# A change to a kernel

A Trainium2 kernel in Tile. Each change is traced through the code before it is run; then its result is given, and at the end why.

## The inputs

From the reference program:

~~~python
D_MODEL = 1024
BATCH = 1
SEQ = 512
DEPTH = 2
HEAD_DIM = 64
N_GROUP_HEADS = 4
GROUP_WIDTH = N_GROUP_HEADS * HEAD_DIM
MIX_WIDTH = 4 * GROUP_WIDTH
MLA_Q_RANK = 256
MLA_KV_RANK = 128
MLA_NOPE = 64
MLA_ROPE = 32
MLA_V = 64
SWA_KV_HEADS = 2
SWA_WINDOW = 128
IDX_HEADS = 8
IDX_DIM = 32
DSA_TOPK = 256
FOX_HEADS = 4
D_FF = 4 * D_MODEL
ROPE_THETA = 10000.0
Q_BLOCK = 128
EPS = 1e-6
IN_SPLITS = (
    MLA_Q_RANK, MLA_KV_RANK, MLA_ROPE,
    GROUP_WIDTH, SWA_KV_HEADS * HEAD_DIM, SWA_KV_HEADS * HEAD_DIM,
    GROUP_WIDTH, GROUP_WIDTH, GROUP_WIDTH, IDX_HEADS * IDX_DIM, IDX_DIM, IDX_HEADS,
    GROUP_WIDTH, GROUP_WIDTH, GROUP_WIDTH, FOX_HEADS,
)
IN_WIDTH = sum(IN_SPLITS)
DEPTH_2 = 1
HEADS_PER_GROUP = 8
ATTN_GROUPS = ((128, 1), (512, 4), (2048, 16))
N_GROUPS = len(ATTN_GROUPS)
N_ATTN_HEADS = N_GROUPS * HEADS_PER_GROUP
ATTN_WIDTH = HEADS_PER_GROUP * HEAD_DIM
QKV_WIDTH = N_GROUPS * 3 * ATTN_WIDTH
BLOCK = 128
POOL_WINDOWS = (2, 4, 8, 16)
def setup_inputs(seed=0):
    out = dict(first_inputs(seed))
    for name, value in second_inputs(seed + 1).items():
        if name != "x":
            out[name + "_2"] = value
    return out
def setup_inputs(seed=0):
    import zlib
    import numpy as np
    out = dict(_drawn_inputs(seed))
    spreads = {}
    factors = {'mla_q_norm': 8.0,
     'mla_kv_norm': 6.039,
     'swa_sinks': 8.0,
     'fox_b_f': 2.867,
     'norm_g_2': 3.683,
     'b_ada_2': 8.0,
     'pool_scale_2': 3.308}
    for name, (base, spread) in spreads.items():
        noise = np.random.default_rng([zlib.crc32(name.encode()), seed]).standard_normal(out[name].shape)
        drawn = base * np.exp(spread * noise) if base else spread * noise
        out[name] = __import__('jax').numpy.asarray(drawn.astype(out[name].dtype))
    for name, factor in factors.items():
        out[name] = (out[name] * factor).astype(out[name].dtype)
    return out
~~~

## The kernel

This version passes the check below. Parts that the changes do not touch are left out, as marked.

~~~python
import math
from contextlib import ExitStack
import numpy as np
import concourse.bass as bass
import concourse.tile as tile
from concourse import mybir
from concourse._compat import with_exitstack
from concourse.masks import make_identity
F32 = mybir.dt.float32
F32R = mybir.dt.float32r
AF = mybir.ActivationFunctionType
ALU = mybir.AluOpType
PSUM = bass.MemoryType.PSUM
DRAM = bass.MemoryType.DRAM
P = 128
S = 512
NB = S // P
D = 1024
KD = D // P
DFF = 4096
HALF = 512
NEG = -1.0e30
TAKEN = -3.0e38
# ... lines 24 to 32 stand in the diff
FULL = ((0,), (1, 3), (2,))
BAND = ((0, 2), (1, 3))
A_Q, A_KV, A_KR = 0, 256, 384
B_Q, B_K, B_V = 416, 672, 800
C_Q, C_K, C_V = 928, 1184, 1440
C_I, C_W = 1696, 1984
D_Q, D_K, D_V, D_F = 1992, 2248, 2504, 2760
IN_W = 2764
I_N = D_Q - C_I
QKV2, Z2, U2, ZP2, GA2, GP2 = 0, 4608, 5120, 5632, 6144, 7168
def f(ap):
    return ap.bitcast(F32)
def halves(ap):
    return ap[:, :HALF], ap[:, HALF:]
class Kern:
    def __init__(self, ctx, tc, t):
# ... lines 49 to 54 left out
        self.hp = E(tc.tile_pool(name="hp", bufs=1))
        self.wp = E(tc.tile_pool(name="wp", bufs=1))
        self.tmp = E(tc.tile_pool(name="tmp", bufs=1))
        self.small = E(tc.tile_pool(name="small", bufs=1))
        self.dram = E(tc.tile_pool(name="dram", bufs=1, space=DRAM))
        self.ps = E(tc.tile_pool(name="ps", bufs=2, space=PSUM))
# ... lines 61 to 64 left out
        self.x = self.xp.tile([P, NB, D], F32, tag="x", name="x")
# ... lines 66 to 69 left out
        self.lo_engine = nc.gpsimd
# ... lines 71 to 78 left out
    def name(self, s):
        self.n += 1
        return f"{s}_{self.n}"
    def psum(self, tag, cols=HALF):
        return self.ps.tile([P, cols], F32, tag=tag, name=self.name(tag), bufs=BANKS[tag])
    def scratch(self):
        return self.tmp.tile([P, D], F32, tag="tmp", name=self.name("tmp"), bufs=TMPS)
    def half(self):
        return self.tmp.tile([P, S], F32, tag="t2", name=self.name("t2"), bufs=HALVES)
    def stat(self, cols=16):
        return self.small.tile([P, 16], F32, tag="st", name=self.name("st"), bufs=11)[:, :cols]
# ... lines 90 to 113 left out
        hi = self.wp.tile([P, 1024], F32R, tag="whi", name=self.name("whi"), bufs=HIS)[:, :m]
# ... lines 115 to 126 left out
    def mm3(self, out, lhsT, rhs, first, last):
        mm = self.nc.tensor.matmul
        mm(out, lhsT[0], rhs[0], start=first, stop=False)
        mm(out, lhsT[0], rhs[1], start=False, stop=False)
        mm(out, lhsT[1], rhs[0], start=False, stop=last)
    def split(self, hi, lo, src, scale=None):
        if scale is None:
            self.nc.scalar.activation(hi, src, AF.Copy)
            self.nc.vector.tensor_tensor(lo, src, f(hi), ALU.subtract)
        else:
            self.nc.scalar.activation(hi, src, AF.Copy, scale=scale)
            self.nc.vector.scalar_tensor_tensor(lo, src, scale, f(hi), ALU.mult, ALU.subtract)
    def token_proj(self, hT, chunks, blk, cols):
        out = self.psum("acc")[:, :cols]
        kts = [(c, k) for c in chunks for k in range(c[0].shape[1])]
        for n, (c, k) in enumerate(kts):
            tok = slice(blk * P, (blk + 1) * P)
            self.mm3(
                out,
                (hT[0][:, n, tok], hT[1][:, n, tok]),
# ... lines 147 to 151 left out
    def feature_proj(self, hT, chunk, at, tag="acc"):
        out = self.psum(tag)
        kt = chunk[0].shape[1]
        for k in range(kt):
            self.mm3(
                out,
                (chunk[0][:, k, at : at + P], chunk[1][:, k, at : at + P]),
# ... lines 159 to 163 left out
    def rstd(self, ss, width):
        v = self.stat(ss.shape[1])
        self.nc.vector.tensor_scalar(v, ss, 1.0 / width, EPS, ALU.mult, ALU.add)
        return self.rsqrt(v)
    def rsqrt(self, v):
        nc = self.nc
        n = v.shape[1]
        y, a = self.stat(n), self.stat(n)
        nc.scalar.activation(a, v, AF.Ln)
        nc.scalar.activation(y, a, AF.Exp, scale=-0.5)
        nc.vector.tensor_tensor(a, y, y, ALU.mult)
        nc.vector.tensor_tensor(a, a, v, ALU.mult)
# ... lines 176 to 181 stand in the diff
        return r
    def new_hT(self):
        return (
            self.hp.tile([P, KD, S], F32R, tag="hTh", name=self.name("hTh")),
            self.hp.tile([P, KD, S], F32R, tag="hTl", name=self.name("hTl")),
        )
    def norm_to_hT(self, g):
# ... lines 189 to 198 stand in the diff
        self.turns += 1
        return self.psum(("tp", "tq", "tp")[self.turns % 3])
    def turn(self, hT, h, b):
        for q in range(2):
            pt = self.turn_bank()
            for k in range(4):
                at = (q * 4 + k) * P
                self.nc.tensor.transpose(pt[:, k * P : (k + 1) * P], h[:, at : at + P], self.ident)
            o = [t[:, q * 4 : q * 4 + 4, b * P : (b + 1) * P] for t in hT]
            self.split(o[0], o[1], pt.rearrange("p (k c) -> p k c", k=4))
    def rope(self, dst, src, tab, b):
        nc = self.nc
        H, d = src.shape[1], src.shape[2]
# ... lines 212 to 216 left out
        nc.vector.tensor_tensor(dst, src, full, ALU.mult)
        nc.vector.tensor_tensor(t[:, :, 0:h], src[:, :, h:d], lo_s, ALU.mult)
        nc.vector.tensor_tensor(t[:, :, h:d], src[:, :, 0:h], hi_s, ALU.mult)
        nc.gpsimd.tensor_tensor(dst, dst, t, ALU.add)
    def seg(self):
        return tuple(
            self.att.tile([P, 4, S], F32R, tag="seg", name=self.name("seg"), bufs=SEGS) for _ in range(2)
        )
    def new_v(self):
        return tuple(
            self.att.tile([P, NB, P], F32R, tag="v", name=self.name("v"), bufs=self.vbufs) for _ in range(2)
        )
# ... lines 229 to 236 stand in the diff
        offs, tot = [], 0
        for k0, n, _ in spans:
            offs.append(tot)
            tot += n
        pb = self.att.tile([P, 1280], F32, tag="p", name=self.name("p"), bufs=PBUFS)
        hd["p"], hd["at"] = pb, offs
        mx, sm, nm, rc = (self.astat() for _ in range(4))
        for i, (k0, n, mask) in enumerate(spans):
            sc = self.psum("sc")[:, :n]
            tok = slice(i * P, (i + 1) * P)
            self.mm3(
                sc, tuple(a[:, tok] for a in hd["q"]), tuple(a[:, k0 : k0 + n] for a in hd["k"]), True, True
# ... lines 249 to 251 left out
            nc.vector.tensor_tensor_reduce(
                out=pb[:, offs[i] : offs[i] + n], in0=sc, in1=mask, scale=1.0, scalar=TAKEN,
                op0=ALU.add, op1=ALU.max, accum_out=mx[:, i : i + 1],
            )
        if hd.get("sink") is not None:
            nc.vector.tensor_scalar(nm, mx, hd["sink"], -1.0, ALU.max, ALU.mult)
        else:
            nc.vector.tensor_scalar(nm, mx, -hd["scale"], None, ALU.mult)
        for i, (k0, n, _) in enumerate(spans):
            s = pb[:, offs[i] : offs[i] + n]
            nc.scalar.activation(
                s, s, AF.Exp, bias=nm[:, i : i + 1], scale=hd["scale"], accum_out=sm[:, i : i + 1]
            )
        if hd.get("sink") is not None:
            es = self.astat()
            nc.scalar.activation(es, nm, AF.Exp, bias=hd["sink"])
            nc.vector.tensor_tensor(sm, sm, es, ALU.add)
        nc.vector.reciprocal(rc, sm)
        for i, (k0, n, _) in enumerate(spans):
            s = pb[:, offs[i] : offs[i] + n]
            nc.scalar.activation(s, s, AF.Copy, scale=rc[:, i : i + 1])
    def new_pt(self):
        return self.att.tile([P, 2, S], F32R, tag="pt", name=self.name("pt"), bufs=self.pts)
    def mixed_pair(self, heads, v, order):
# ... lines 276 to 278 left out
        for x, hd in enumerate(heads):
            self.softmax(hd)
            spans = hd["spans"]
            pv = self.psum("pv")
            nmm = 0
            for group in order:
                pt = self.psum("tp")
                at, cols = 0, []
                for j in group:
                    who = [i for i, (k0, n, _) in enumerate(spans) if k0 <= j * P < k0 + n]
                    cols.append((j, at, who))
                    for i in who:
                        src = hd["at"][i] + j * P - spans[i][0]
                        nc.tensor.transpose(pt[:, at : at + P], hd["p"][:, src : src + P], self.ident)
                        at += P
                th = self.new_pt()
                self.split(th[:, 0, :at], th[:, 1, :at], pt[:, :at])
# ... lines 296 to 316 stand in the diff
                        n == len(mixes) - 1,
                    )
                xs = self.x[:, b, half * HALF : (half + 1) * HALF]
                self.nc.vector.tensor_tensor(xs, out, xs, ALU.add)
    def plan_layer(self, l):
        t, ch = self.t, self.chunk
        w_in = t["w_in"][l]
        plan = []
        def tok(a, z, kt):
            for k in range(0, KD, kt):
                plan.append(ch(w_in[k * P : min(k + kt, KD) * P, a:z]))
        def out(br):
            for half in range(2):
                plan.append(
                    ch(t["w_out"][l, br * 256 : (br + 1) * 256, half * HALF : (half + 1) * HALF])
                )
        for what in ORDER:
            if what == "L":
                tok(A_Q, B_Q, 2)
            elif what == "I":
                tok(C_I, D_Q, 3)
            elif what == "A":
                plan.append(ch(t["mla_w_uq"][l]))
                plan.append(ch(t["mla_w_ukv"][l]))
            elif what in "Z123":
                pass
            elif what == "B":
                for a in (B_Q, B_K):
                    tok(a, a + 256, 4)
            elif what == "C":
                for a in (C_Q, C_K, C_V):
                    tok(a, a + 256, 4)
            elif what == "D":
                for n in range(4):
                    plan.append(ch(w_in[:, D_Q + n * P : D_Q + (n + 1) * P]))
            elif what == "V":
                tok(D_V, IN_W, 3)
            else:
                out("abcd".index(what))
        for c in range(8):
            for n in range(4):
                a = c * HALF + n * P
                plan.append(ch(t["w_up"][l, :, a : a + P]))
                if l == 0 and 4 * c + n in range(4, 28):
                    part, k = divmod(4 * c + n - 4, KD)
# ... lines 362 to 386 left out
    def indexer(self, l, hT):
# ... lines 388 to 390 left out
        acc = self.att.tile([P, 256 + 384 + 512], F32, tag="dsa", name=self.name("dsa"), bufs=1)
# ... lines 392 to 397 left out
        def rotate(b):
            pj = self.token_proj(hT, chunks, b, I_N)
# ... lines 400 to 418 left out
    def index_scores(self, b):
# ... lines 420 to 426 left out
        qst = self.att.tile([P, 8, P], F32R, tag="pt", name=self.name("qst"), bufs=self.pts)
# ... lines 428 to 434 left out
        for h in range(8):
            sc = self.psum("sc")[:, :n]
            nc.tensor.matmul(sc, qst[:, h], kst[:, :n], start=True, stop=True)
            e = self.att.tile([P, S], F32, tag="bias", name=self.name("rel"), bufs=2)[:, :n]
# ... lines 439 to 442 left out
    def lagged(self, first, then):
        last = first(0)
        for b in range(1, NB + 1):
            now = first(b) if b < NB else None
            then(b - 1, last)
            last = now
    def topk(self, b):
        nc = self.nc
        at = self.tc.cur_priority
        self.tc.cur_priority = at + 20000
        a, n = self.dsa[b]
        for _ in range(TOPK // 8):
# ... lines 455 to 459 left out
    def roped(self, hT, ch, sg, at, take=None):
        nc = self.nc
        step = 2 if take else 1
        def rotate(b):
            pj = self.token_proj(hT, ch, b, 256)
# ... lines 465 to 467 left out
            self.rope(rv[:, ::step], pj[:, :n].rearrange("p (h c) -> p h c", c=64), self.rope64, b)
            if take:
                nc.gpsimd.tensor_copy(rv[:, 1::2], rv[:, ::2])
                take(b, pj[:, n:256])
            return r
        def turn(b, r):
            pt = self.psum("tq")[:, :256]
            for c in range(2):
                nc.tensor.transpose(pt[:, c * P : (c + 1) * P], r[:, c * P : (c + 1) * P], self.ident)
            o = [t[:, at : at + 2, b * P : (b + 1) * P] for t in sg]
            self.split(o[0], o[1], pt.rearrange("p (m c) -> p m c", m=2))
        self.lagged(rotate, turn)
    def layer(self, l, hT):
        mixed = {}
        for what in ORDER:
            if what == "L":
                self.latent_inputs(l, hT)
            elif what == "I":
                self.indexer(l, hT)
            elif what in "123":
                self.index_scores(int(what))
                self.topk(int(what))
            elif what == "A":
                self.lat += (self.weights(2),)
                mixed["a"] = [self.latent_pair(0)]
            elif what == "Z":
                mixed["a"].append(self.latent_pair(1))
            elif what == "B":
                mixed["b"] = self.window(l, hT)
            elif what == "C":
                mixed["c"] = self.selected(l, hT)
            elif what == "D":
                mixed["d"] = self.forgetting(l, hT)
# ... lines 501 to 507 stand in the diff
        g = self.half()[:, :384]
        nc.sync.dma_start(g[:, 0:256], t["mla_q_norm"][l].partition_broadcast(P))
        nc.sync.dma_start(g[:, 256:384], t["mla_kv_norm"][l].partition_broadcast(P))
        cT = [self.mix() for _ in range(3)]
        kr = self.att.tile([P, NB, 32], F32, tag="kr", name=self.name("kr"), bufs=1)
        ss = self.stat(2 * NB).rearrange("p (b k) -> p b k", b=NB)
        hs = [self.scratch() for _ in range(2)]
        part = (slice(0, 256), slice(256, 384))
        at = lambda b: hs[b // 2][:, b % 2 * 512 : b % 2 * 512 + 384]
        for b in range(NB):
            pj = self.token_proj(hT, ch, b, 416)
            c = at(b)
            nc.scalar.activation(c, pj[:, 0:384], AF.Copy)
            self.rope(kr[:, b].unsqueeze(1), pj[:, 384:416].unsqueeze(1), self.rope32, b)
            e = self.half()
            for k, cs in enumerate(part):
                nc.scalar.activation(e[:, cs], c[:, cs], AF.Square, accum_out=ss[:, b, k : k + 1])
        nc.vector.tensor_scalar(ss[:, :, 1], ss[:, :, 1], 2.0, None, ALU.mult)
        r = self.rstd(ss.rearrange("p b k -> p (b k)"), 256)
        for b in range(NB):
            c = at(b)
            for k, cs in enumerate(part):
                nc.vector.scalar_tensor_tensor(
                    c[:, cs], c[:, cs], r[:, 2 * b + k : 2 * b + k + 1], g[:, cs], ALU.mult, ALU.mult
# ... lines 532 to 535 left out
            tok = slice(b * P, (b + 1) * P)
            for k in range(3):
                self.split(cT[k][:, 0, tok], cT[k][:, 1, tok], pt[:, k * P : (k + 1) * P])
        self.lat = (cT, kr)
    def latent_pair(self, n):
# ... lines 541 to 544 left out
        def heads(b):
            tok = slice(b * P, (b + 1) * P)
# ... lines 547 to 552 left out
            qk = self.half()[:, :384].rearrange("p (h c) -> p h c", c=96)
            src = pq[:, :192].rearrange("p (h c) -> p h c", c=96)
# ... lines 555 to 561 left out
            src = pk[:, :256].rearrange("p (h c) -> p h c", c=128)
# ... lines 563 to 566 left out
        def turn(b, qk):
            pt = self.psum("tq")
            for c in range(4):
                nc.tensor.transpose(pt[0:96, c * P : (c + 1) * P], qk[:, c], self.ident)
            o = [x[0:96, :, b * P : (b + 1) * P] for x in sg]
            self.split(o[0], o[1], pt[0:96].rearrange("p (m c) -> p m c", m=4))
        self.lagged(heads, turn)
        return self.mixed_pair([dict(
            q=tuple(x[0:96, a] for x in sg), k=tuple(x[0:96, 2 + a] for x in sg), spans=self.full_spans,
            scale=96.0 ** -0.5,
        ) for a in range(2)], v, FULL)
    def two_pairs(self, sg, vs, order, **kw):
        out = []
        for n in range(2):
            heads = []
            for a in range(2):
                rows = slice(a * 64, a * 64 + 64)
# ... lines 584 to 588 left out
    def window(self, l, hT):
# ... lines 590 to 593 left out
        vs = [self.new_v() for _ in range(2)]
# ... lines 595 to 601 left out
        return self.two_pairs(
            sg, vs, BAND, spans=spans, scale=0.125, sink=lambda h: sink[:, h : h + 1]
        )
    def gated_values(self, l, hT):
        nc, t = self.nc, self.t
        ch = self.weights(3)
        vs = [self.new_v() for _ in range(2)]
# ... lines 609 to 612 left out
        for b in range(NB):
            pj = self.token_proj(hT, ch, b, 260)
# ... lines 615 to 620 left out
        nc.scalar.activation(a, a, AF.Exp, scale=-1.0)
# ... lines 622 to 635 left out
    def forgetting(self, l, hT):
        nc = self.nc
        sg = self.seg()
        for n in range(4):
            (c,) = self.weights()
            pj = self.feature_proj(hT, c, 0)
            self.split(sg[0][:, n], sg[1][:, n], pj, 0.125 if n < 2 else None)
        vs, cum, ncum = self.gated
        def spans(hh):
# ... lines 645 to 650 left out
            nrow = self.att.tile([P, S], F32, tag="nrow", name=self.name("nrow"), bufs=1)
            nc.scalar.copy(nrow, pr)
            def bias(i, m):
                o = self.att.tile([P, S], F32, tag="bias", name=self.name("bias"), bufs=2)[:, :m]
                nc.vector.scalar_tensor_tensor(
                    o, nrow[:, :m], cum[:, i, hh : hh + 1], self.causal[:, S - m :], ALU.add, ALU.add
                )
                return o
            return [(0, (i + 1) * P, bias) for i in range(NB)]
        return self.two_pairs(sg, vs, FULL, spans=lambda h: lambda: spans(h), scale=1.0)
    def selected(self, l, hT):
# ... lines 662 to 665 left out
        vs = [self.new_v() for _ in range(2)]
        for b in range(NB):
            pj = self.token_proj(hT, ch, b, 256)
            for n in range(2):
                self.put_v(vs[n], b, pj[:, n * P : (n + 1) * P].rearrange("p (h c) -> p h c", c=64))
        return self.two_pairs(sg, vs, FULL, spans=[(0, n, a) for a, n in self.dsa], scale=0.125)
    def first_tiles(self, hT, chunks):
        outs = [self.psum(("acc", "sc")[n // 2]) for n in range(len(chunks))]
        for half in range(2):
            cs = slice(half * 256, (half + 1) * 256)
            for out, c in zip(outs, chunks):
                for k in range(KD):
                    self.mm3(
                        out[:, cs], (c[0][:, k], c[1][:, k]), (hT[0][:, k, cs], hT[1][:, k, cs]),
                        k == 0, k == KD - 1,
                    )
        return outs
# ... lines 683 to 694 stand in the diff
                    (w,) = self.weights()
                    pj = self.feature_proj(hT, w, 0)
                a = self.fp.tile([P, 2, S], F32R, tag="act", name=self.name("act"), bufs=9)
                r = self.scratch()
                nc.scalar.activation(r[:, :S], pj, AF.Relu)
                nc.scalar.activation(a[:, 0], r[:, :S], AF.Square)
                nc.gpsimd.tensor_tensor(r[:, S:], r[:, :S], r[:, :S], ALU.mult)
                nc.vector.tensor_tensor(a[:, 1], r[:, S:], f(a[:, 0]), ALU.subtract)
                acts.append(a)
                if l == 0 and 4 * c + n in range(4, 28):
                    self.modulation(*divmod(4 * c + n - 4, KD))
            def group(b, half, ws):
                out = self.psum(("acc", "sc")[b % 2])
                tok = slice(b * P, (b + 1) * P)
                for n, a in enumerate(acts):
                    w = ws[n // 2]
                    self.mm3(
                        out, (a[:, 0, tok], a[:, 1, tok]), (w[0][:, n % 2], w[1][:, n % 2]), n == 0, n == 3
                    )
                xs = self.x[:, b, half * HALF : (half + 1) * HALF]
                nc.vector.tensor_tensor(xs, out, xs, ALU.add)
            if c == 7:
                self.lo_engine = nc.gpsimd
# ... lines 718 to 726 left out
    def first(self):
        tc, t = self.tc, self.t
        with ExitStack() as es:
# ... lines 730 to 733 left out
            for l in range(2):
                with ExitStack() as e2:
                    self.att = e2.enter_context(tc.tile_pool(name=f"att{l}", bufs=1))
# ... lines 737 to 747 left out
    def ffn_row(self, ap):
        r = self.fp.tile([P, D], F32, tag="row", name=self.name("row"), bufs=3)
        self.nc.sync.dma_start(r, ap.partition_broadcast(P))
        return r
    def between(self):
        nc, fp = self.nc, self.fp
        rows = [self.ffn_row(r) for r in (self.t["final_norm"], self.mod[1])]
        shift = self.small.tile([P, KD], F32, tag="shift", name="shift")
        nc.sync.dma_start(shift, self.mod[0].rearrange("(k p) -> p k", p=P))
        self.v1 = self.small.tile([P, NB], F32, tag="v1", name="v1")
# ... lines 758 to 772 stand in the diff
                nc.vector.scalar_tensor_tensor(h[:, cs], x[:, cs], r, rows[1][:, cs], ALU.mult, ALU.mult)
                pt = self.turn_bank()
                for k in range(4):
                    at = q * HALF + k * P
                    nc.tensor.transpose(pt[:, k * P : (k + 1) * P], h[:, at : at + P], self.ident)
                for k in range(4):
                    at = q * 4 + k
                    hi, lo = (t[:, at, b * P : (b + 1) * P] for t in hT)
                    src, s = pt[:, k * P : (k + 1) * P], shift[:, at : at + 1]
                    nc.scalar.activation(hi, src, AF.Identity, bias=s)
                    nc.vector.scalar_tensor_tensor(lo, src, s, f(hi), ALU.add, ALU.subtract)
        return hT
    def modulation(self, part, k):
        nc, t, ap = self.nc, self.t, self.fp
        (w,) = self.weights()
        if part == 0 and k == 0:
            self.mod = self.dram.tile([3, D], F32, tag="mod", name="mod")
# ... lines 790 to 794 left out
        if k == 0:
            self.ada = ap.tile([P, D], F32, tag="ada", name=f"ada{part}", bufs=1)
            nc.vector.tensor_scalar(self.ada, w, c, None, ALU.mult)
        else:
            nc.vector.scalar_tensor_tensor(self.ada, w, c, self.ada, ALU.mult, ALU.add)
        if k < KD - 1:
            return
        parts = [ap.tile([P, D], F32R, tag="ada_s", name=f"ada_s{part}_{i}", bufs=2) for i in range(2)]
        self.split(parts[0], parts[1], self.ada)
        row = ap.tile([2, D], F32, tag="ada_row", name=f"ada_row{part}", bufs=1)
        b = ap.tile([2, D], F32, tag="ada_b", name=f"ada_b{part}", bufs=1)
        nc.sync.dma_start(b[0:1], t["b_ada_2"][0:1, part * D : (part + 1) * D])
        for half in range(2):
            cs = slice(half * HALF, (half + 1) * HALF)
            o = self.psum("tp")
# ... lines 810 to 817 left out
    def bias_tables(self):
# ... lines 819 to 821 left out
        with self.tc.tile_pool(name="bias", bufs=1) as bp:
# ... lines 823 to 833 left out
            for g, (a, n) in enumerate(((0, 384), (384, 256), (640, 256))):
                src = tb[g * 8 : g * 8 + 8, a : a + n]
# ... lines 836 to 838 left out
    def bias_tile(self, h):
        o = self.b2()
        at = 0
        for g, n in enumerate((256, 128, 128)):
            base = self.bt[g * 8 + h, 0:1, P - 1 : P]
            src = bass.AP(tensor=base.tensor, offset=base.offset, ap=[[383, P], [1, n]])
# ... lines 845 to 847 left out
    def plan_second(self):
# ... lines 849 to 852 left out
        def pair(hp):
            plan.append(cols(Z2 + hp * P))
            for g, which in HEADS2:
                plan.append(cols(QKV2 + g * 1536 + which * 512 + hp * P))
# ... lines 857 to 867 left out
        for n in range(8 + GATES):
            if n >= GATES:
                plan.append(br("w_attn_br_2", n - GATES))
            if n < 8:
                plan += [cols(GP2 + n * P), br("w_pool_br_2", n), cols(GA2 + n * P)]
        for half in range(2):
            for k in range(4):
                plan.append(
                    ch(t["w_out_2"][0, k * 256 : (k + 1) * 256, half * HALF : (half + 1) * HALF])
                )
        return plan
    def sigmoid(self, dst, src):
        nc = self.nc
        nc.scalar.activation(dst, src, AF.Exp, scale=-1.0)
        nc.vector.tensor_scalar(dst, dst, 1.0, None, ALU.add)
        nc.vector.reciprocal(dst, dst)
    def b2(self):
        return self.att.tile([P, S], F32, tag="b2", name=self.name("b2"), bufs=B2S)
    def new_qk(self):
        return self.att.tile([P, 2, S], F32R, tag="qk", name=self.name("qk"), bufs=QKS)
    def silu(self, src):
        o, e = self.b2(), self.b2()
        self.nc.scalar.copy(o, src)
# ... lines 891 to 896 stand in the diff
        if hp == 0:
            ready = self.first_tiles(hT, self.weights(FIRST))
        def proj():
            if ready:
                return ready.pop(0)
            (c,) = self.weights()
            return self.feature_proj(hT, c, 0)
        sz = self.silu(proj())
        qk, vs = {}, {}
        for g, which in HEADS2:
# ... lines 907 to 912 stand in the diff
                qk[g, which] = o
                continue
            vT = self.half()
            nc.scalar.copy(nat(vT), perm(pj))
            v = self.new_v()
            pt = self.psum("tq")
            for b in range(NB):
                nc.tensor.transpose(pt[:, b * P : (b + 1) * P], vT[:, b * P : (b + 1) * P], self.ident)
            self.split(v[0], v[1], pt.rearrange("p (b c) -> p b c", b=NB))
            vs[g] = v
        return sz, qk, vs
    def pair_attention(self, hp, sz, qk, vs):
        nc = self.nc
        st = self.att.tile([P, NB, 4], F32, tag="st0", name=self.name("st0"), bufs=2)
        st1 = self.att.tile([P, 2, 2, 2, NB], F32, tag="st1", name=self.name("st1"), bufs=2)
        bias = [self.bias_tile(2 * hp + a) for a in range(2)]
# ... lines 929 to 965 stand in the diff
        nc.sync.dma_start(sp, dr.rearrange("(l c) (a k) -> l c a k", c=4, a=2))
        ms = self.att.tile([P, 3, 2, NB], F32, tag="ms", name=self.name("ms"), bufs=2)
        m0 = sp[:, :, :, 0].rearrange("p c a -> p a c")
        d0 = sp[:, :, :, 1].rearrange("p c a -> p a c")
        M, den, w = (
            self.att.tile([P, 2, NB], F32, tag=k, name=self.name(k), bufs=2) for k in ("M", "den", "wd")
        )
        nc.vector.tensor_tensor(M, st1[:, 0, :, 0], st1[:, 1, :, 0], ALU.max)
        nc.vector.tensor_tensor(M, M, m0, ALU.max)
        nc.vector.tensor_tensor(ms[:, 0], m0, M, ALU.subtract)
        nc.vector.tensor_tensor(ms[:, 1], st1[:, 0, :, 0], M, ALU.subtract)
        nc.vector.tensor_tensor(ms[:, 2], st1[:, 1, :, 0], M, ALU.subtract)
        nc.scalar.activation(ms, ms, AF.Exp)
        nc.vector.tensor_tensor(den, ms[:, 0], d0, ALU.mult)
        for g in range(2):
            nc.vector.tensor_tensor(w, ms[:, g + 1], st1[:, g, :, 1], ALU.mult)
            nc.vector.tensor_tensor(den, den, w, ALU.add)
        nc.vector.reciprocal(den, den)
        for g in range(3):
            nc.vector.tensor_tensor(ms[:, g], ms[:, g], den, ALU.mult)
        dr = self.dram.tile([S, 2], F32, tag="x1", name=self.name("x1"), bufs=2)
        f0p = self.att.tile([P, NB, 2], F32, tag="f0p", name=self.name("f0p"), bufs=2)
        nc.vector.tensor_copy(f0p, ms[:, 0].rearrange("p a c -> p c a"))
        nc.sync.dma_start(dr.rearrange("(l c) a -> l c a", c=4), f0p)
        f0 = self.att.tile([P, NB, 2], F32, tag="f0", name=self.name("f0"), bufs=2)
        nc.sync.dma_start(f0, dr.rearrange("(b p) a -> p b a", p=P))
        turn = lambda t: t.rearrange("p (l c) -> p l c", c=4)
        for a in range(2):
            pv = self.psum("pv")
            pvc = pv.rearrange("p (c l) -> p c l", c=4)
            for g in (1, 2, 0):
                for i in range(NB):
                    at = starts[g][i]
                    fac = f0[:, i, a : a + 1] if g == 0 else ms[:, g, a, i : i + 1]
                    e = pbs[a][:, at : at + width(g, i)]
                    nc.scalar.activation(e, e, AF.Copy, scale=fac)
                if g:
                    pt = self.psum("tp")
                    for i in range(NB):
                        at = starts[g][i]
                        nc.tensor.transpose(pt[:, i * P : (i + 1) * P], pbs[a][:, at : at + P], self.ident)
                    th = self.new_pt()
# ... lines 1008 to 1014 stand in the diff
                    at = 0
                    for j in js:
                        for i in range(j, min(j + 2, NB)):
                            src = starts[0][i] + (0 if i > j or i == 0 else P)
                            nc.tensor.transpose(pt[:, at : at + P], pbs[a][:, src : src + P], self.ident)
                            at += P
                    for x, z in ((0, 2 * P), (2 * P, at)) if at < S else ((0, S),):
                        h = (z - x + 2 * P - 1) // (2 * P)
                        to = [th[:, y, x:z].rearrange("p (h c l) -> p h c l", h=h, c=4) for y in range(2)]
                        self.split(to[0], to[1], pt[:, x:z].rearrange("p (h l c) -> p h c l", h=h, c=4))
# ... lines 1025 to 1036 stand in the diff
        nc = self.nc
        u = self.b2()
        (c,) = self.weights()
        nc.scalar.copy(u, self.feature_proj(hT, c, 0))
        s = u
        for i in range(g + 1):
            w = 1 << i
            z = self.b2()
            nc.gpsimd.tensor_copy(z[:, 0:w], s[:, 0:w])
            nc.gpsimd.tensor_tensor(z[:, w:], s[:, w:], s[:, : S - w], ALU.add)
# ... lines 1047 to 1050 left out
        pl = self.tmp.tile([P, 2, S], F32R, tag="tmp", name=self.name("pl"), bufs=TMPS)
        self.split(pl[:, 0], pl[:, 1], u)
        (c,) = self.weights()
        return pl, self.silu(self.feature_proj(hT, c, 0))
    def pool_mix(self, g, pl, sz):
        (w,) = self.weights()
        o = self.psum("acc")
        self.mm3(o, (w[0][:, 0], w[1][:, 0]), (pl[:, 0], pl[:, 1]), True, True)
        self.nc.vector.scalar_tensor_tensor(sz, o, self.psc[:, g : g + 1], sz, ALU.mult, ALU.mult)
        self.split(self.azp[0][:, g], self.azp[1][:, g], sz)
    def gates(self, n, hT):
        both = (self.b2(), self.b2()) if n % 2 else halves(self.scratch())
# ... lines 1063 to 1070 left out
    def second(self, hT):
        nc, t, tc = self.nc, self.t, self.tc
        xs = self.dram.tile([S, D], F32, tag="xs", name="xs")
        for b in range(NB):
            nc.sync.dma_start(xs[b * P : (b + 1) * P, :], self.x[:, b])
        aza = self.xp.tile([P, 2, 4, S], F32R, tag="x", name="aza")
        self.aza = (aza[:, 0], aza[:, 1])
        with tc.tile_pool(name="att2", bufs=1) as self.att:
            self.vbufs, self.pts = V2S, PT2
            azp = self.att.tile([P, 2, 4, S], F32R, tag="azp", name="azp")
            self.azp = (azp[:, 0], azp[:, 1])
            self.psc = self.att.tile([P, 4], F32, tag="psc", name="psc")
            nc.sync.dma_start(self.psc, t["pool_scale_2"][0].rearrange("(g p) -> p g", p=P))
            self.short = self.att.tile([P, 4, 16], F32, tag="short", name="short")
            nc.sync.dma_start(self.short, t["c_short"].partition_broadcast(P))
            self.pair_attention(0, *self.pair_inputs(0, hT))
            last = None
            for g in (3, 2, 1, 0):
                now = self.pool_inputs(g, hT)
                if last:
                    self.pool_mix(g + 1, *last)
                last = now
            for hp in range(1, 4):
                pair = self.pair_inputs(hp, hT)
                if hp == 1:
                    self.pool_mix(0, *last)
                self.pair_attention(hp, *pair)
            mg, ready = [], []
            for n in range(8 + GATES):
                if n >= GATES:
                    (c,) = self.weights()
# ... lines 1102 to 1108 stand in the diff
                    ready.append(self.gates(n, hT))
            xb = self.hp.tile([P, NB, D], F32, tag="hTh", name="xb")
            rows = self.hp.tile([P, 4, D], F32, tag="hTl", name="rows")
            gate, fg = rows[:, 0], rows[:, 1]
            nc.sync.dma_start(gate, self.mod[2].partition_broadcast(P))
            nc.sync.dma_start(fg, t["final_g_2"].partition_broadcast(P))
            for b in range(NB):
                nc.sync.dma_start(xb[:, b], xs[b * P : (b + 1) * P, :])
            ss = self.att.tile([P, NB, 2], F32, tag="ss", name="ss")
            r1 = self.rsqrt(self.v1)
            for half in range(2):
                ws = self.weights(4)
                cs = slice(half * HALF, (half + 1) * HALF)
                for b in range(NB):
                    out = self.psum(("acc", "sc")[b % 2])
                    tok = slice(b * P, (b + 1) * P)
                    for k in range(8):
                        w = ws[k // 2]
                        self.mm3(
                            out, (mg[k][:, 0, tok], mg[k][:, 1, tok]), (w[0][:, k % 2], w[1][:, k % 2]),
                            k == 0, k == 7,
                        )
                    y = self.scratch()
                    nc.vector.tensor_tensor(y[:, :HALF], out, gate[:, cs], ALU.mult)
                    nc.vector.scalar_tensor_tensor(
                        xb[:, b, cs], xb[:, b, cs], r1[:, b : b + 1], y[:, :HALF], ALU.mult, ALU.add
                    )
                    nc.scalar.activation(
                        y[:, HALF:], xb[:, b, cs], AF.Square, accum_out=ss[:, b, half : half + 1]
                    )
                    if half == 1:
                        s1 = self.stat(1)
                        nc.vector.tensor_tensor(s1, ss[:, b, 0:1], ss[:, b, 1:2], ALU.add)
                        r = self.rstd(s1, D)
                        for h in range(2):
                            c = slice(h * HALF, (h + 1) * HALF)
# ... lines 1145 to 1176 left out
    for at, width, top, dil, sub in ((0, 384, 255, 1, 1), (384, 256, 127, 4, 1), (640, 256, 127, 16, 4)):
# ... lines 1178 to 1212 left out
~~~

## The check

Each version is built for the chip and then run in the instruction-level simulator with its race detector on. The run must end, and the outputs must be finite and agree with the reference within bounds. A version can fail by a data race, a semaphore race, a deadlock, NaN or inf, wrong values, a read of memory that it has not written, or a refusal by the build. The simulator fills memory that was never written with NaN and refuses most reads of bytes that still belong to an earlier tile. Tile gives a tile its slot at its first write; tiles of one tag take their slots in the order in which the code first writes them, while other ready work may be reordered; a deadlock over slots is found when the kernel is built. The race detector takes semaphore waits and drains, with what follows from them, as order. Queue order serves between TensorE's matmuls and transposes, except in the row-tile case below; on another engine it does not order a compute instruction's write after an earlier compute instruction's read, whatever the distance. It also counts as data races, when nothing orders them, two engines on one PSUM bank and 32-partition quadrant, reads included; two matmuls from different row tiles of one tiling mode into one bank and quadrant; and two Pool instructions in which different Q7 cores both read or both write the same 16 partitions, the cores being counted from each operand's start partition. A wait on an engine's compute instruction covers its earlier compute instructions. Most reads of SBUF or PSUM bytes last written under another tensor's name are refused, padding included.

## Change 1, to the kernel above

~~~diff
--- before.py
+++ after.py
@@ -24,9 +24,9 @@
 EPS = 1e-6
 TOPK = 128
 SEGS, MIXES, PBUFS, PTS, VS = 4, 4, 3, 2, 8
-QKS, V2S, PB2, B2S, GATES, PT2 = 8, 8, 2, 8, 4, 2
+QKS, V2S, PB2, B2S, GATES, PT2 = 6, 7, 2, 7, 4, 2
 AHEAD, RAWS, HIS, TMPS, HALVES = 2, 3, 4, 3, 4
-FIRST = 3
+FIRST, KZS = 3, 2
 ORDER = "LI123AZVDCaBdcb"
 BANKS = {"acc": 2, "tq": 1, "tp": 2, "sc": 2, "pv": 1}
 HEADS2 = ((0, 0), (0, 1), (1, 0), (1, 1), (2, 0), (2, 1), (1, 2), (2, 2), (0, 2))
@@ -176,6 +176,8 @@
         nc.vector.tensor_scalar(a, a, -0.5, 1.5, ALU.mult, ALU.add)
         nc.vector.tensor_tensor(y, y, a, ALU.mult)
         return y
+    def squares(self, dump, src, ms):
+        self.nc.scalar.activation(dump, src, AF.Square, scale=D ** -0.5, accum_out=ms)
     def row(self, ap):
         r = self.scratch()
         self.nc.sync.dma_start(r, ap.partition_broadcast(P))
@@ -189,10 +191,16 @@
         nc = self.nc
         hT = self.new_hT()
         for b in range(NB):
-            h, ss = self.scratch(), self.stat(1)
-            nc.scalar.activation(h, self.x[:, b], AF.Square, accum_out=ss)
-            r = self.rstd(ss, D)
-            nc.vector.scalar_tensor_tensor(h, self.x[:, b], r, g, ALU.mult, ALU.mult)
+            h, ms = self.scratch(), self.stat(2)
+            for q in range(2):
+                cs = slice(q * HALF, (q + 1) * HALF)
+                self.squares(h[:, cs], self.x[:, b, cs], ms[:, q : q + 1])
+            v = self.stat(1)
+            nc.vector.tensor_scalar(v, ms[:, 0:1], ms[:, 1:2], EPS, ALU.add, ALU.add)
+            r = self.rsqrt(v)
+            for q in range(2):
+                cs = slice(q * HALF, (q + 1) * HALF)
+                nc.vector.scalar_tensor_tensor(h[:, cs], self.x[:, b, cs], r, g[:, cs], ALU.mult, ALU.mult)
             self.turn(hT, h, b)
         return hT
     def turn_bank(self):
@@ -229,8 +237,8 @@
     def put_v(self, v, b, src):
         o = [t[:, b].rearrange("p (h c) -> p h c", c=64) for t in v]
         self.split(o[0], o[1], src)
-    def pv(self, out, v, j, th, first, last):
-        self.mm3(out, tuple(x[:, j] for x in v), th, first, last)
+    def pv(self, out, v, x, j, th, first, last):
+        self.mm3(out[0:64], tuple(y[:, j, x * 64 : x * 64 + 64] for y in v), th, first, last)
     def softmax(self, hd):
         nc = self.nc
         spans = hd["spans"] = hd["spans"]() if callable(hd["spans"]) else hd["spans"]
@@ -296,21 +304,21 @@
                 for j, a, who in cols:
                     w = len(who) * P
                     self.pv(
-                        pv[:, who[0] * P : who[0] * P + w], v, j,
+                        pv[:, who[0] * P : who[0] * P + w], v, x, j,
                         (th[:, 0, a : a + w], th[:, 1, a : a + w]), nmm == 0, nmm == total - 1,
                     )
                     nmm += 1
             rows = slice(x * 64, x * 64 + 64)
-            self.split(m[rows, 0], m[rows, 1], pv[rows])
+            self.split(m[rows, 0], m[rows, 1], pv[0:64])
         return m
     def mix(self):
         return self.att.tile([P, 2, S], F32R, tag="mix", name=self.name("mix"), bufs=MIXES)
-    def w_out(self, mixes):
+    def w_out(self, mixes, tags=("acc",)):
         cs = self.weights(2)
         for b in range(NB):
             tok = slice(b * P, (b + 1) * P)
             for half, c in enumerate(cs):
-                out = self.psum("acc")
+                out = self.psum(tags[b % len(tags)])
                 for n, m in enumerate(mixes):
                     self.mm3(
                         out, (m[:, 0, tok], m[:, 1, tok]), (c[0][:, n], c[1][:, n]), n == 0,
@@ -501,7 +509,7 @@
             elif what == "V":
                 self.gated_values(l, hT)
             else:
-                self.w_out(mixed[what])
+                self.w_out(mixed[what], ("acc", "sc") if what == ORDER[-1] else ("acc",))
     def latent_inputs(self, l, hT):
         nc, t = self.nc, self.t
         ch = self.weights(4)
@@ -683,12 +691,12 @@
     def ffn(self, l):
         nc = self.nc
         hT = self.norm_to_hT(self.row(self.t["norm2"][l]))
-        self.lo_engine = nc.vector
         for c in range(8):
             acts, ready = [], []
             for n in range(4):
                 if c == 0 and n == 0:
                     ready = self.first_tiles(hT, self.weights(2))
+                    self.lo_engine = nc.vector
                 if ready:
                     pj = ready.pop(0)
                 else:
@@ -758,15 +766,16 @@
         hT = self.new_hT()
         for b in range(NB):
             x, h = self.x[:, b], fp.tile([P, D], F32, tag="nh", name=self.name("nh"), bufs=3)
-            ss, v1 = self.stat(2), self.v1[:, b : b + 1]
-            nc.scalar.activation(h, x, AF.Square, accum_out=ss[:, 0:1])
-            eng = nc.vector if b == NB - 1 else nc.gpsimd
-            eng.tensor_tensor(x, x, rows[0], ALU.mult)
-            nc.scalar.activation(h, x, AF.Square, accum_out=ss[:, 1:2])
-            nc.vector.tensor_scalar(v1, ss[:, 0:1], 1.0 / D, EPS, ALU.mult, ALU.add)
-            v = self.stat(1)
-            nc.vector.tensor_scalar(v, v1, EPS, None, ALU.mult)
-            nc.vector.scalar_tensor_tensor(v, ss[:, 1:2], 1.0 / D, v, ALU.mult, ALU.add)
+            ms, v, v1 = self.stat(4), self.stat(1), self.v1[:, b : b + 1]
+            for q in range(2):
+                cs = slice(q * HALF, (q + 1) * HALF)
+                self.squares(h[:, cs], x[:, cs], ms[:, q : q + 1])
+                eng = nc.vector if b == NB - 1 else nc.gpsimd
+                eng.tensor_tensor(x[:, cs], x[:, cs], rows[0][:, cs], ALU.mult)
+                self.squares(h[:, cs], x[:, cs], ms[:, 2 + q : 3 + q])
+            nc.vector.tensor_scalar(v1, ms[:, 0:1], ms[:, 1:2], EPS, ALU.add, ALU.add)
+            nc.vector.scalar_tensor_tensor(v, v1, EPS, ms[:, 2:3], ALU.mult, ALU.add)
+            nc.vector.tensor_tensor(v, v, ms[:, 3:4], ALU.add)
             r = self.rsqrt(v)
             for q in range(2):
                 cs = slice(q * HALF, (q + 1) * HALF)
@@ -891,6 +900,8 @@
         self.sigmoid(e, o)
         self.nc.vector.tensor_tensor(o, o, e, ALU.mult)
         return o
+    def head_rows(self, a):
+        return slice(a * 64, a * 64 + 64)
     def pair_inputs(self, hp, hT):
         nc = self.nc
         ready = []
@@ -907,6 +918,14 @@
             perm = (lambda a: a) if g == 0 else (lambda a: a.rearrange("p (l c) -> p c l", c=4))
             nat = (lambda a: a) if g == 0 else (lambda a: a.rearrange("p (c l) -> p c l", c=4))
             pj = proj()
+            if g and which == 1:
+                o = self.att.tile([P, 2, 2, S], F32R, tag="kz", name=self.name("kz"), bufs=KZS)
+                for a in range(2):
+                    rows, other = self.head_rows(a), self.head_rows(1 - a)
+                    nc.gpsimd.memset(f(o[other, :, a]), 0.0)
+                    self.split(nat(o[rows, 0, a]), nat(o[rows, 1, a]), perm(pj[rows]))
+                qk[g, which] = o
+                continue
             if which < 2:
                 o = self.new_qk()
                 self.split(nat(o[:, 0]), nat(o[:, 1]), perm(pj), 0.125 if which == 0 else None)
@@ -929,37 +948,47 @@
         pbs = [self.att.tile([P, 1920], F32, tag="p", name=self.name("p"), bufs=PB2) for _ in range(2)]
         starts = ([0, 128, 384, 640], [896 + i * P for i in range(NB)], [1408 + i * P for i in range(NB)])
         width = lambda g, i: 2 * P if g == 0 and i else P
-        for g in range(3):
+        m_to = [[st[:, :, 2 * a] for a in range(2)]] + [[st1[:, g, a, 0] for a in range(2)] for g in range(2)]
+        d_to = [[st[:, :, 2 * a + 1] for a in range(2)]] + [[st1[:, g, a, 1] for a in range(2)] for g in range(2)]
+        def logits(g, a, i, sc):
+            at, n = starts[g][i], width(g, i)
+            m = bias[a][:, 256 - n : 256] if g == 0 else bias[a][:, 128 + g * P : 256 + g * P]
+            nc.vector.tensor_tensor_reduce(
+                out=pbs[a][:, at : at + n], in0=sc, in1=m, scale=1.0, scalar=TAKEN,
+                op0=ALU.add, op1=ALU.max, accum_out=m_to[g][a][:, i : i + 1],
+            )
+        def exps(g, a):
+            nm = self.stat(NB)
+            nc.vector.tensor_scalar(nm, m_to[g][a], -1.0, None, ALU.mult)
+            for i in range(NB):
+                s = pbs[a][:, starts[g][i] : starts[g][i] + width(g, i)]
+                nc.scalar.activation(
+                    s, s, AF.Exp, bias=nm[:, i : i + 1], accum_out=d_to[g][a][:, i : i + 1]
+                )
+        for i in range(NB):
+            n, scs = width(0, i), [self.psum("sc") for _ in range(2)]
+            for x, y in ((0, 0), (0, 1), (1, 0)):
+                for a in range(2):
+                    rows = self.head_rows(a)
+                    nc.tensor.matmul(
+                        scs[a][:, :n], qk[0, 0][rows, x, i * P : (i + 1) * P],
+                        qk[0, 1][rows, y, (i + 1) * P - n : (i + 1) * P], start=x + y == 0, stop=x == 1,
+                    )
             for a in range(2):
-                rows = slice(a * 64, a * 64 + 64)
-                pb = pbs[a]
-                q = tuple(qk[g, 0][rows, i] for i in range(2))
-                k = tuple(qk[g, 1][rows, i] for i in range(2))
-                nm = self.stat(NB)
-                if g == 0:
-                    m_to = [st[:, i, 2 * a : 2 * a + 1] for i in range(NB)]
-                    d_to = [st[:, i, 2 * a + 1 : 2 * a + 2] for i in range(NB)]
-                else:
-                    m_to = [st1[:, g - 1, a, 0, i : i + 1] for i in range(NB)]
-                    d_to = [st1[:, g - 1, a, 1, i : i + 1] for i in range(NB)]
-                for i in range(NB):
-                    n, at = width(g, i), starts[g][i]
-                    k0 = (i + 1) * P - n
-                    m = bias[a][:, 256 - n : 256] if g == 0 else bias[a][:, 128 + g * P : 256 + g * P]
-                    sc = self.psum("sc")[:, :n]
-                    tok = slice(i * P, (i + 1) * P)
-                    self.mm3(
-                        sc, tuple(x[:, tok] for x in q), tuple(x[:, k0 : k0 + n] for x in k), True, True
-                    )
-                    nc.vector.tensor_tensor_reduce(
-                        out=pb[:, at : at + n], in0=sc, in1=m, scale=1.0, scalar=TAKEN,
-                        op0=ALU.add, op1=ALU.max, accum_out=m_to[i],
-                    )
-                mm = st[:, :, 2 * a] if g == 0 else st1[:, g - 1, a, 0]
-                nc.vector.tensor_scalar(nm, mm, -1.0, None, ALU.mult)
-                for i in range(NB):
-                    s = pb[:, starts[g][i] : starts[g][i] + width(g, i)]
-                    nc.scalar.activation(s, s, AF.Exp, bias=nm[:, i : i + 1], accum_out=d_to[i])
+                logits(0, a, i, scs[a][:, :n])
+        for a in range(2):
+            exps(0, a)
+        for g in (1, 2):
+            q, k = qk[g, 0], qk[g, 1]
+            for i in range(NB):
+                tok = slice(i * P, (i + 1) * P)
+                sc = self.psum("sc")[:, : 2 * P]
+                part = [sc[:, a * P : (a + 1) * P] for a in range(2)]
+                self.mm3(sc, (q[:, 0, tok], q[:, 1, tok]), (k[:, 0, :, tok], k[:, 1, :, tok]), True, True)
+                for a in range(2):
+                    logits(g, a, i, part[a])
+            for a in range(2):
+                exps(g, a)
         dr = self.dram.tile([S, 4], F32, tag="x0", name=self.name("x0"), bufs=2)
         nc.sync.dma_start(dr.rearrange("(b p) k -> p b k", p=P), st)
         sp = self.att.tile([P, NB, 2, 2], F32, tag="sp", name=self.name("sp"), bufs=2)
@@ -1008,7 +1037,7 @@
                     self.split(th[:, 0], th[:, 1], pt)
                     for i in range(NB):
                         c = slice(i * P, (i + 1) * P)
-                        self.pv(pv[:, c], vs[g], i, (th[:, 0, c], th[:, 1, c]), g == 1 and i == 0, False)
+                        self.pv(pv[:, c], vs[g], a, i, (th[:, 0, c], th[:, 1, c]), g == 1 and i == 0, False)
                     continue
                 for js in ((0, 2), (1, 3)):
                     pt, th = self.psum("tp"), self.new_pt()
@@ -1025,12 +1054,12 @@
                     for y, j in enumerate(js):
                         w = min(2 * P, S - j * P)
                         self.pv(
-                            pvc[:, :, j * 32 : j * 32 + w // 4], vs[0], j,
+                            pvc[:, :, j * 32 : j * 32 + w // 4], vs[0], a, j,
                             [th[:, x, y * 2 * P : y * 2 * P + w] for x in range(2)], False, j == 3,
                         )
             rows = slice(a * 64, a * 64 + 64)
             nc.vector.tensor_tensor(
-                turn(sz[rows]), pv[rows].rearrange("p (c l) -> p l c", c=4), turn(sz[rows]), ALU.mult
+                turn(sz[rows]), pv[0:64].rearrange("p (c l) -> p l c", c=4), turn(sz[rows]), ALU.mult
             )
         self.split(self.aza[0][:, hp], self.aza[1][:, hp], sz)
     def pool_inputs(self, g, hT):
@@ -1102,7 +1131,7 @@
                     p, a = ready[n - GATES]
                     nc.vector.tensor_tensor(a, self.feature_proj(self.aza, c, 0), a, ALU.mult)
                     nc.gpsimd.tensor_tensor(a, a, p, ALU.add)
-                    m = self.new_qk()
+                    m = self.new_qk() if len(mg) < QKS else self.new_pt()
                     self.split(m[:, 0], m[:, 1], a)
                     mg.append(m)
                 if n < 8:
~~~

### Trace

1. The diff, in its order.
- Constants: QKS 8→6, V2S 8→7, B2S 8→7, new KZS=2.
- `squares`, `norm_to_hT`: sums of squares in two halves, scale D**-0.5.
- `pv`, `mixed_pair`: output moves to PSUM partitions 0-63, with 64 columns of v.
- `w_out`: optional "sc" banks for the last branch.
- `ffn`: `lo_engine` is switched after the first `weights(2)`.
- `between`: squares and the gain multiply by halves.
- `pair_inputs`: tag "kz", [P,2,2,S], with a Pool memset on half the partitions.
- `pair_attention`: scores for group 0 interleave two heads; groups 1 and 2 use one 256-column matmul over kz.
- `second`: the last `mg` tiles come from tag "pt".

2. Norms. `scale=D ** -0.5` gives x²/1024 per element, so `ms[:, 0:1] + ms[:, 1:2] + EPS` equals the former `ss/D + EPS`. In `between`, v = v1*EPS + ms2 + ms3, the former formula. The multiply writes `x[:, cs]` after the first square read that same half; Tile orders the WAR. Both ms columns are written by `accum_out` before the tensor_scalar. The "st" ring has 11 slots and a block needs four or five, so the values and slots hold.

3. `pv` in `mixed_pair`. For x=1, lhsT is `y[:, j, 64:128]`, 128×64, and out is `pv[0:64]`. The first matmul has start True, clearing bits of the bank in quadrants 0-1; the others add or overwrite per column. Then `split(m[64:128, 0], ..., pv[0:64])`: ScalarE reads partitions 0-63 and writes 64-127. VectorE's subtract has src in PSUM at 0 and `f(hi)` in SBUF at 64. Is that pair refused? The Trainium skill's VectorE page says the back end compares start partitions of the SBUF inputs; here only one input is SBUF. The same holds for the last multiply, `pv[0:64]` with `sz[rows]`. There is one "pv" bank, so head 1's start waits for head 0's reads by slot release. Nothing fails here.

4. Group 0 scores. For i=0, n=128; for i=1..3, n=256. `scs` takes two "sc" banks; head 0 uses rows 0-63 and head 1 rows 64-127. Are two row tiles in one bank? Each head keeps its own tile for all three matmuls, and a slot is handed on only after VectorE's reduce, which waited for the matmuls. (0,0) starts, (0,1) adds, (1,0) stops. hi·hi, hi·lo, lo·hi are all present.

5. Groups 1, 2. `k[:, 0, :, tok]` is [128,2,128], 256 columns matching sc. Column block a is q (both heads) against kz block a, whose other head's rows are zero, so each block gives one head's logits. Who writes all of kz? `split(o[rows, 0, a], o[rows, 1, a])` writes the head's 64 rows for hi and lo, and `memset(f(o[other, :, a]), 0.0)` writes the other 64 for both. All four quarters are covered; no NaN is read. The memset writes through an F32 view of an F32R tile; whether the builder minds is not shown.

6. Slots and space. Each pair now takes 4 qk (0,0),(0,1),(1,0),(2,0) of 6 slots, 2 kz of 2, and 6 v of 7. The next pair's later tiles wait for the former pair's readers, which come earlier in the code, so no cycle. `mg` takes 6 qk then 2 pt, all free after attention. Bytes per partition: kz adds 2×8192 = 16384; qk saves 8192, v 2048, b2 2048; net +4096. The total cannot be formed from the printed lines. "b2" at 7: in `gates` odd n hold 2 each and two odd entries live at most, plus one being consumed; temporaries are left out.

7. The memset on Pool. `nc.gpsimd.memset(f(o[other, :, a]), 0.0)`: for a=0, `other` is 64-127; for a=1, 0-63. Cores are counted from the operand's start partition, so for a=0 core 0 writes 64-79 and core 3 writes 112-127. A full 128-partition Pool instruction has core 4 writing 64-79. Do the two meet unordered? The check counts different Q7 cores both writing the same 16 partitions, which by its wording needs no shared bytes. The skill's GPSIMD page states that consecutive Pool instructions are no barrier between cores.

8. Neighbours on Pool. After `if c == 7: self.lo_engine = nc.gpsimd`, the weight stream's low halves go to Pool, on tiles such as `whi` of 128 partitions; the exact line is left out. `proj()` calls `self.weights()` just before the memset, with AHEAD=2. The `pool_inputs` lines `nc.gpsimd.tensor_copy(z[:, 0:w], ...)` and `tensor_tensor(z[:, w:], ...)` also write 128 partitions and follow pair 0.

9. What could order them? By its tile access the memset depends on the kz slot. For pair 0 both kz slots are fresh, so it waits on no reader of kz; it does not depend on pj. A later weight low half waits, among others, for its raw DMA and its slot's old reader, neither of which need follow the memset; a prefetched one before it is consumed later than the memset. If nothing else makes a wait, queue order alone remains. These are different tiles, so no printed line makes a wait for shared data.

10. Other halves. The two memsets use cores 0-3 on disjoint partitions and do not meet each other. The `w_out` "sc" banks and the moved `lo_engine` are ordered by tile dependencies.

11. Weighing. The arithmetic, slots and banks hold. The riskiest access is the memset from partition 64, whose cores differ from those of the full-width Pool work around it, with no wait found. The forecast is a data race on Pool; the doubt is whether the detector pairs accesses to different tiles, and hidden lines could supply a wait. Space and the F32 view are lesser risks.

Verdict before the run: it fails with a data race (chance of passing: 42 in 100).

### Result

The version passed the check.

## Why change 1 passed

A near version deadlocked:

~~~text
DeadlockException: Deadlock detected!
Tile pt_3030_16960 (needed by I-16961, InstActivation from kernel.py::134) is waiting for a slot of tag 'pt' of pool 'att2' (bufs=2); all of that tag's slots are held by pt_3020_16912, pt_3025_16936.
Tile acc_3057_17128 (needed by I-17129, InstMatmult from kernel.py::129) is waiting for a slot of tag 'acc' of pool 'ps' (bufs=2); all of that tag's slots are held by acc_3045_17004, acc_3049_17062.
Tile sc_3063_17173 (needed by I-17174, InstMatmult from kernel.py::129) is waiting for a slot of tag 'sc' of pool 'ps' (bufs=2); all of that tag's slots are held by sc_3047_17033, sc_3051_17091.
[cut]
~~~

From that version to this one:

~~~diff
--- before.py
+++ after.py
@@ -25,5 +25,5 @@
 TOPK = 128
 SEGS, MIXES, PBUFS, PTS, VS = 4, 4, 3, 2, 8
-QKS, V2S, PB2, B2S, GATES, PT2 = 5, 8, 2, 8, 4, 2
+QKS, V2S, PB2, B2S, GATES, PT2 = 6, 7, 2, 7, 4, 2
 AHEAD, RAWS, HIS, TMPS, HALVES = 2, 3, 4, 3, 4
 FIRST, KZS = 3, 2
@@ -966,14 +966,16 @@
                     s, s, AF.Exp, bias=nm[:, i : i + 1], accum_out=d_to[g][a][:, i : i + 1]
                 )
+        for i in range(NB):
+            n, scs = width(0, i), [self.psum("sc") for _ in range(2)]
+            for x, y in ((0, 0), (0, 1), (1, 0)):
+                for a in range(2):
+                    rows = self.head_rows(a)
+                    nc.tensor.matmul(
+                        scs[a][:, :n], qk[0, 0][rows, x, i * P : (i + 1) * P],
+                        qk[0, 1][rows, y, (i + 1) * P - n : (i + 1) * P], start=x + y == 0, stop=x == 1,
+                    )
+            for a in range(2):
+                logits(0, a, i, scs[a][:, :n])
         for a in range(2):
-            rows = self.head_rows(a)
-            for i in range(NB):
-                n = width(0, i)
-                sc = self.psum("sc")[:, :n]
-                self.mm3(
-                    sc, tuple(qk[0, 0][rows, x, i * P : (i + 1) * P] for x in range(2)),
-                    tuple(qk[0, 1][rows, x, (i + 1) * P - n : (i + 1) * P] for x in range(2)), True, True,
-                )
-                logits(0, a, i, sc)
             exps(0, a)
         for g in (1, 2):
~~~

The place most easily broken is the tail of `second`. All eight `mg` tiles must be held together, because the final loop reads `mg[k]` for k 0 to 7 in each output block. They come from `m = self.new_qk() if len(mg) < QKS else self.new_pt()`, both shaped `[P, 2, S]`. With `QKS` 6 and `PT2` 2 the slots number 6 + 2 = 8, exactly enough.

The near version had `QKS` 5, so 5 + 2 = 7. The eighth tile asked for a third 'pt' slot. The message shows this: `pt_3030_16960` waits while `pt_3020_16912` and `pt_3025_16936` hold both slots; likely these are the last three `mg` tiles. No slot can come free, since their last readers, in the last output block, stand behind blocks that need the eighth tile. The 'acc' and 'sc' waits likely follow from the same block.

The sixth slot costs 4096 bytes per partition, repaid by one slot each of "v" and "b2" at 2048. Seven "v" slots still cover the six tiles of a pair. The rule, that a tile waits for a free slot of its tag and the build refuses a cycle, comes from the check and the message. The score loops also differ, but the message names no tile of theirs as the first wait, and in `pair_attention` each "sc" tile is freed by its own `logits`.

The trace in hindsight. The forecast of step 11, built on steps 7 to 9, went wrong. Step 7 read the rule on Q7 cores so that it "by its wording needs no shared bytes", and step 9 ended with "no printed line makes a wait". The check names partitions and does not say whether the two accesses must share bytes, a doubt that step 11 itself named. Step 9 also went from different tiles to no wait, although the check counts what follows from a wait as order and most lines of the weight stream are left out. The memset of "kz", the weight low halves and the `z` tiles are distinct live tiles, and reuse of a slot is ordered by Tile. The two memsets of one "kz" tile write opposite partition halves. So no printed pair from different cores shares bytes. The detector's silence may come from an order made by waits, some of them perhaps in unprinted lines. The core mapping itself was right, and the hazard on shared partitions is real on trn2.

Step 6 gave the right count, "`mg` takes 6 qk then 2 pt", but did not say that all eight live until the final loop, so the zero margin was missed. Step 2's "four or five" statistics are four in the printed lines.

To carry over. When a change spreads long-lived tiles over two tags, count all that are live at the last reader against the sum of both `bufs`, and those of each tag against its own `bufs`; before forecasting a Pool race between Q7 cores, set out for both accesses the partitions and the chain of waits, and hold the forecast loosely where the lines that could make a wait are not printed.
